# A change to a kernel

A Trainium2 kernel in Tile for eight cores. Each change is traced through the code before it is run; then its result is given, and at the end why.

## The inputs

From the reference program:

~~~python
D_MODEL = 1024
BATCH = 1
SEQ = 256
DEPTH = 2
MIX_WIDTH = D_MODEL
DN_HEAD_DIM = 128
DN_WIDTH = D_MODEL // 2
DN_HEADS = DN_WIDTH // DN_HEAD_DIM
SB_HEAD_DIM = 64
SB_WIDTH = MIX_WIDTH - DN_WIDTH
SB_HEADS = SB_WIDTH // SB_HEAD_DIM
CONV_K = 4
CHUNK = 64
SB_BLOCK = 128
D_FF = 2816
N_EXPERTS = 8
TOP_K = 2
D_FF_EXPERT = 3584
N_DENSE = (DEPTH + 1) // 2
N_MOE = DEPTH // 2
EPS = 1e-6
IN_SPLITS = (DN_WIDTH, DN_WIDTH, DN_WIDTH, DN_WIDTH, DN_HEADS, DN_HEADS, SB_WIDTH, SB_WIDTH, SB_WIDTH)
P_IN = sum(IN_SPLITS)
kernel_name = "hybrid_deltanet_stickbreaking_moe"
_drawn_inputs = setup_float32
def setup_float32(seed: int = 0) -> dict:
    key = jax.random.key(0)
    ks = jax.random.split(key, 19)
    def normal(k, shape, scale):
        return jax.random.normal(k, shape, jnp.float32) * scale
    def gain(k, shape):
        return 1.0 + 0.05 * jax.random.normal(k, shape, jnp.float32)
    x = normal(ks[0], (BATCH, SEQ, D_MODEL), 1.0)
    norm_mix_pre = gain(ks[1], (DEPTH, D_MODEL))
    norm_mix_post = gain(ks[2], (DEPTH, D_MODEL))
    norm_ffn_pre = gain(ks[3], (DEPTH, D_MODEL))
    norm_ffn_post = gain(ks[4], (DEPTH, D_MODEL))
    w_in = normal(ks[5], (DEPTH, D_MODEL, P_IN), D_MODEL ** -0.5)
    conv_w = normal(ks[6], (DEPTH, CONV_K, 3 * DN_WIDTH), CONV_K ** -0.5)
    dn_a_log = jnp.log(jax.random.uniform(ks[7], (DEPTH, DN_HEADS), jnp.float32, 1.0, 16.0))
    dt = jnp.exp(jax.random.uniform(ks[8], (DEPTH, DN_HEADS), jnp.float32, math.log(1e-3), math.log(1e-1)))
    dn_dt_bias = dt + jnp.log(-jnp.expm1(-dt))
    dn_norm_w = gain(ks[9], (DEPTH, DN_HEAD_DIM))
    sb_norm_w = gain(ks[10], (DEPTH, SB_HEAD_DIM))
    w_out = normal(ks[11], (DEPTH, MIX_WIDTH, D_MODEL), MIX_WIDTH ** -0.5)
    ffn_w_gate = normal(ks[12], (N_DENSE, D_MODEL, D_FF), D_MODEL ** -0.5)
    ffn_w_up = normal(ks[13], (N_DENSE, D_MODEL, D_FF), D_MODEL ** -0.5)
    ffn_w_down = normal(ks[14], (N_DENSE, D_FF, D_MODEL), D_FF ** -0.5)
    router_w = normal(ks[15], (N_MOE, D_MODEL, N_EXPERTS), D_MODEL ** -0.5)
    moe_w_gate = normal(ks[16], (N_MOE, N_EXPERTS, D_MODEL, D_FF_EXPERT), D_MODEL ** -0.5)
    moe_w_up = normal(ks[17], (N_MOE, N_EXPERTS, D_MODEL, D_FF_EXPERT), D_MODEL ** -0.5)
    moe_w_down = normal(ks[18], (N_MOE, N_EXPERTS, D_FF_EXPERT, D_MODEL), D_FF_EXPERT ** -0.5)
    return {"x": x, "norm_mix_pre": norm_mix_pre, "norm_mix_post": norm_mix_post,
            "norm_ffn_pre": norm_ffn_pre, "norm_ffn_post": norm_ffn_post, "w_in": w_in,
            "conv_w": conv_w, "dn_a_log": dn_a_log, "dn_dt_bias": dn_dt_bias, "dn_norm_w": dn_norm_w,
            "sb_norm_w": sb_norm_w, "w_out": w_out, "ffn_w_gate": ffn_w_gate, "ffn_w_up": ffn_w_up,
            "ffn_w_down": ffn_w_down, "router_w": router_w, "moe_w_gate": moe_w_gate,
            "moe_w_up": moe_w_up, "moe_w_down": moe_w_down}
def setup_float32(seed=0):
    import zlib
    import numpy as np
    out = dict(_drawn_inputs(seed))
    spreads = {}
    factors = {}
    for name, (base, spread) in spreads.items():
        noise = np.random.default_rng([zlib.crc32(name.encode()), seed]).standard_normal(out[name].shape)
        drawn = base * np.exp(spread * noise) if base else spread * noise
        out[name] = __import__('jax').numpy.asarray(drawn.astype(out[name].dtype))
    for name, factor in factors.items():
        out[name] = (out[name] * factor).astype(out[name].dtype)
    return out
def setup_inputs():
    return {k: jnp.asarray(v).astype(jnp.bfloat16) for k, v in setup_float32(0).items()}
~~~

## The kernel

This version passes the check below. Parts that the changes do not touch are left out, as marked.

~~~python
import math
from concourse import mybir
import concourse.bass as bass
from concourse.kernels.custom_comms.mesh import tile_mesh_einops_device
A = mybir.AluOpType
F = mybir.ActivationFunctionType
BF = mybir.dt.bfloat16
HF = mybir.dt.float16
FP = mybir.dt.float32
I32 = mybir.dt.int32
SYNC = mybir.DependencyInfo(mybir.DependencyClass.Sync, mybir.DependencyReason.DATA)
MESH = ("core_a", "core_b", "hbm")
GROUPS = [list(range(8))]
T = 256
D = 1024
NEG = -30000.0
EPS = 1e-6
FF = 3584
HSCALE = 1.0 / 16.0
def input_shard_spec():
    return {
        "ffn_w_gate": (None, None, MESH),
        "ffn_w_up": (None, None, MESH),
        "ffn_w_down": (None, MESH, None),
        "moe_w_gate": (None, MESH, None, None),
        "moe_w_up": (None, MESH, None, None),
        "moe_w_down": (None, MESH, None, None),
    }
class Kernel:
    def __init__(self, tc, ins, outs):
        self.tc, self.nc, self.ins, self.out = tc, tc.nc, ins, outs[0]
        self.uid = 0
    def nm(self, base):
        self.uid += 1
        return f"{base}_{self.uid}"
    TAGS = {
# ... lines 37 to 40 left out
    def sb(self, tag, shape, dt, pool=None):
        return (pool or self.mix).tile(shape, dt, name=self.nm(tag), tag=self.TAGS.get(tag, tag) if pool is None else tag)
    def ps(self, shape=(128, 512), dt=FP):
        return self.psum.tile(list(shape), dt, name=self.nm("ps"), tag="ps")
    def mm(self, out, lhsT, rhs, start, stop):
        return self.nc.tensor.matmul(out, lhsT, rhs, start=start, stop=stop)
    def warm(self, n, rhs):
        k, cols = rhs.partition_size(), rhs.free_size()
        for _ in range(n):
            self.mm(self.scr[:, 0:cols], self.ident16[0:k], rhs, True, True)
    def act(self, out, in_, func, **kw):
        return self.nc.scalar.activation(out=out, in_=in_, func=func, **kw)
    def tt(self, out, a, b, op, eng=None):
        return (eng or self.nc.vector).tensor_tensor(out=out, in0=a, in1=b, op=op)
    def ts(self, out, a, s1, s2, op0, op1=None, eng=None):
        kw = dict(out=out, in0=a, scalar1=s1, scalar2=s2, op0=op0)
        if op1 is not None:
            kw["op1"] = op1
        return (eng or self.nc.vector).tensor_scalar(**kw)
    def stt(self, out, a, s, b, op0, op1):
        return self.nc.vector.scalar_tensor_tensor(out=out, in0=a, scalar=s, in1=b, op0=op0, op1=op1)
    def cp(self, out, in_, eng=None):
        return (eng or self.nc.vector).tensor_copy(out=out, in_=in_)
    def a2a(self, out, in_):
        tile_mesh_einops_device(self.tc, out, in_, rearrange="R p S f -> S p R f", replica_groups=GROUPS)
    def ag(self, out, in_):
        tile_mesh_einops_device(self.tc, out, in_, repeat="R p f -> S p R f", replica_groups=GROUPS)
    def queue_moe(self):
        wg, wu, wd = (self.ins[k][0, 0] for k in ("moe_w_gate", "moe_w_up", "moe_w_down"))
        q = []
        half = FF // 2
        for h in range(2):
            for k in range(8):
                for dst, src in ((self.mg, wg), (self.mu, wu)):
                    t = dst[k][h]
                    if t is not None:
                        q.append((lambda t=t: t[:], src[k * 128:(k + 1) * 128, h * half:(h + 1) * half]))
        self.pref = q
        self.md = []
    def put_up(self, ap):
        k = self.late_up.pop(0)
        self.mu[k][1] = ap
        self.pref.append((lambda: ap, self.ins["moe_w_up"][0, 0][k * 128:(k + 1) * 128, FF // 2:]))
    def put_down(self, ap):
        k = len(self.md)
        self.md.append(ap)
        self.pref.append((lambda: ap, self.ins["moe_w_down"][0, 0][k * 128:(k + 1) * 128, :]))
    def slots(self, tags, ups, downs):
        half = FF // 2
        ts = [self.big.tile([128, half * ups + 1024 * downs], BF, name=self.nm("slot"), tag=t) for t in tags]
        for t in ts:
            for i in range(ups):
                self.put_up(t[:, half * i:half * i + half])
        for t in ts:
            for i in range(downs):
                self.put_down(t[:, half * ups + 1024 * i:half * ups + 1024 * i + 1024])
    def queue_late(self, pool):
        for i in range(len(self.late_up)):
            self.put_up(pool.tile([128, FF // 2], BF, name=f"mul{i}")[:])
        for i in range(28 - len(self.md)):
            self.put_down(pool.tile([128, 1024], BF, name=f"md{i}")[:])
    def prefetch(self, n, anchor=None):
        for _ in range(min(n, len(self.pref))):
            dst, src = self.pref.pop(0)
            i = self.nc.sync.dma_start(out=dst(), in_=src)
            if anchor is not None:
                self.tc.add_manual_dep(i.ins, anchor.ins.name, SYNC, reason="prefetch pacing")
    def load_win(self, l, extra=lambda: None, late=0):
        nc, big = self.nc, self.big
        w = self.big.tile([128, 8, 578], BF, name=f"win{l}", tag="win")
        src = self.ins["w_in"][l].rearrange("(k p) n -> p k n", p=128)
        p = self.pid_s
        ba = self.sb("ba8", [128, 8, 8], BF, self.const)
        h = p // 2
        loads = [(128, h * 128 + 512, 128), extra, None, (512, p * 64 + 3080, 64), (0, h * 128, 128), (256, p * 64 + 1024, 64),
                 (320, p * 64 + 1536, 64), (384, p * 64 + 2056, 64), (448, p * 64 + 2568, 64)]
        def column(col, off, n):
            return nc.sync.dma_start(out=w[:, :, col:col + n], in_=src[:, :, bass.ds(off, n)])
        for v in loads[:len(loads) - late]:
            if callable(v):
                v()
            elif v is None:
                nc.sync.dma_start(out=ba[:], in_=src[:, :, 2048:2056])
            else:
                column(*v)
        def rest(anchor):
            for v in loads[len(loads) - late:]:
                self.tc.add_manual_dep(column(*v).ins, anchor.ins.name, SYNC, reason="prefetch pacing")
        self.win_rest = rest
        hg = self.pid_g // 2
        nc.gpsimd.tensor_copy(out=w[:, :, 576:577], in_=ba[:, :, bass.ds(hg, 1)])
        nc.gpsimd.tensor_copy(out=w[:, :, 577:578], in_=ba[:, :, bass.ds(hg + 4, 1)])
        return w
    def load_wout(self, l, anchor=None):
        w = self.big.tile([128, 8, 1024], BF, name=f"wout{l}", tag="wout")
        src = self.ins["w_out"][l]
        for o in (0, 64):
            d = self.nc.sync.dma_start(out=w[o:o + 64], in_=src[8 * o:8 * o + 512, :].rearrange("(r p) n -> p r n", p=64))
            if anchor is not None:
                self.tc.add_manual_dep(d.ins, anchor.ins.name, SYNC, reason="prefetch pacing")
        return w
    def constants(self):
        nc, c = self.nc, self.const
        g = nc.gpsimd
        def t(name, n, dt):
            keep = name in ("ones", "eps", "identf", "ident", "ident16", "cf", "lnq")
            return (c if keep else self.mix).tile([128, n], dt, name=name, tag=name)
# ... lines 148 to 154 left out
        nc.vector.memset(zerof[:], 0.0)
        def sel(out, in_, cmp, fill, step=1, base=0, cm=-1, pat=None):
            g.affine_select(out=out, in_=in_, pattern=pat or [[step, 128]], compare_op=cmp, fill=fill, base=base,
                            channel_multiplier=cm)
        self.identf = t("identf", 128, FP)
        sel(self.identf[:], onef[:], A.is_equal, 0.0)
        self.ident = t("ident", 128, BF)
        g.tensor_copy(out=self.ident[:], in_=self.identf[:])
# ... lines 163 to 194 left out
    def constants2(self):
        mstr, b16 = self.late
        self.stt(self.mN16[:], mstr[:], -1.0, b16[:], A.mult, A.mult)
        self.stt(self.mNoff[:], mstr[:], -1.0, self.mN16[:], A.mult, A.subtract)
        self.ts(self.id16s[:], self.identf[:], 1.0 / HSCALE, None, A.mult)
    def params(self, prn):
        nc, ins = self.nc, self.ins
        self.prm = self.const.tile([128, 96], FP, name="prmT", tag="prmT")
        pt = self.ps((128, 1024), BF)
        nc.tensor.transpose(pt[:, 0:16], prn[:], self.ident[0:16, 0:16])
        self.cp(self.prm[:, 0:16], pt[:, 0:16])
    def params2(self):
        nc, ins = self.nc, self.ins
        prm = self.prm0
        s = nc.sync
        p, h = self.pid_s, self.pid_s // 2
        cw = ins["conv_w"].rearrange("l j n -> (l j) n")
        s.dma_start(out=prm[8:16, :], in_=cw[:, bass.ds(h * 128 + 512, 128)])
        s.dma_start(out=prm[0:8, :], in_=cw[:, bass.ds(h * 128, 128)])
        s.dma_start(out=prm[16:24, 0:64], in_=cw[:, bass.ds(p * 64 + 1024, 64)])
    def params3(self, prm):
        nc = self.nc
        pt = self.ps((128, 1024), BF)
        nc.tensor.transpose(pt[:, 0:32], prm[0:32, :], self.ident[0:32, 0:32])
        self.cp(self.prm[:, 64:88], pt[:, 0:24])
        self.ad = self.const.tile([128, 2, 2], FP, name="adc", tag="adc")
        hg = self.pid_g // 2
        for l in range(2):
            nc.gpsimd.tensor_copy(out=self.ad[:, :, l:l + 1], in_=self.ad8[:, :, bass.ds(hg + 4 * l, 1)])
        self.negA = self.const.tile([128, 2], FP, name="negA", tag="negA")
        self.act(self.negA[:], self.ad[:, 0, :], F.Exp)
        self.ts(self.negA[:], self.negA[:], -1.0, None, A.mult)
        self.diag = [self.make_diag(0, (None, nc.gpsimd, nc.gpsimd))]
    def params4(self):
        nc, ins = self.nc, self.ins
        prn = self.const.tile([64, 128], BF, name="prn2", tag="prn2")
        nc.gpsimd.memset(prn[:], 0.0)
        s, p = nc.sync, self.pid_s
        for i, k in enumerate(("norm_mix_post", "norm_ffn_pre", "norm_ffn_post")):
            s.dma_start(out=prn[16 * i:16 * i + 16, :], in_=ins[k].rearrange("l (c p) -> (l c) p", p=128))
        s.dma_start(out=prn[48:50, 0:64], in_=ins["dn_norm_w"][:, bass.ds((p % 2) * 64, 64)])
        s.dma_start(out=prn[48:50, 64:128], in_=ins["sb_norm_w"][:, :])
        s.dma_start(out=prn[50:52, 64:128], in_=ins["dn_norm_w"][:, bass.ds((p % 2) * 64, 64)])
        self.prn2 = prn
    def params5(self):
        prn, nc = self.prn2, self.nc
        pt = self.ps((128, 1024), BF)
        nc.tensor.transpose(pt[:, 0:64], prn[:], self.ident[0:64, 0:64])
        self.cp(self.prm[:, 16:64], pt[:, 0:48])
        self.cp(self.prm[:, 88:92], pt[:, 48:52])
    def make_diag(self, l, eng, anchor=None):
        dq = self.mix.tile([128, 4, 128], BF, name=f"dq{l}", tag="dq")
        dk = self.mix.tile([128, 4, 128], BF, name=f"dk{l}", tag="dk")
        dv = self.mix.tile([64, 4, 64], BF, name=f"dv{l}", tag="dv")
        r = 4 * l
        for (t, n, o), e in zip(((dk, 128, 72), (dq, 128, 64), (dv, 64, 80)), eng):
            for j in range(4):
                i = self.ts(t[:, j, :], self.ident[0:n, 0:n], self.prm[0:n, o + r + j:o + r + j + 1], None, A.mult, eng=e)
                if anchor is not None:
                    self.tc.add_manual_dep(i.ins, anchor.ins.name, SYNC, reason="after the exchange")
        return dq, dk, dv
    def rsqrt(self, out, in_, scale=1.0, post=None):
        t = self.sb("rsq%d" % in_.free_size(), [128, in_.free_size()], FP)
        n = in_.partition_size()
        self.act(t[0:n], in_, F.Ln, bias=self.eps[0:n, 0:1], scale=scale)
        return self.act(out, t[0:n], F.Exp, scale=-0.5)
    def colnorm(self, y):
        sq = self.sb("nsq", [128, 8, 32], BF)
        self.act(sq[:], y, F.Square)
        p = self.ps()
        for c in range(8):
            self.mm(p[:, 0:32], self.ones[:], sq[:, c, :], c == 0, c == 7)
        if self.scr is not None:
            self.warm(5, sq[:].rearrange("p c t -> p (c t)"))
        r = self.sb("nr", [128, 32], FP)
        self.rsqrt(r[:], p[:, 0:32], scale=1.0 / D)
        return r
    def wvec(self, row):
        return self.prm[:, row:row + 8].unsqueeze(2).to_broadcast([128, 8, 32])
    def residual(self, y, l, row):
        r = self.colnorm(y)
        yw = self.sb("yw", [128, 8, 32], FP)
        self.tt(yw[:], y, self.wvec(row + 8 * l), A.mult)
        self.tt(yw[:], yw[:], r[:].unsqueeze(1).to_broadcast([128, 8, 32]), A.mult)
        self.tt(self.x[:], self.x[:], yw[:], A.add)
    def prenorm(self, l, row, pool=None):
        r = self.colnorm(self.x[:])
        xw = self.sb("xw", [128, 8, 32], FP)
        self.tt(xw[:], self.x[:], self.wvec(row + 8 * l), A.mult)
        h = self.sb("hs", [128, 8, 32], HF, pool)
        self.tt(h[:], xw[:], r[:].unsqueeze(1).to_broadcast([128, 8, 32]), A.mult)
        return h
    def residual_prenorm(self, *a):
        with self.tc.manual_schedule(engines={mybir.EngineType.DVE}):
            return self.residual_prenorm_body(*a)
# ... lines 290 to 292 left out
        x, G = self.x, self.nc.gpsimd
# ... lines 294 to 340 left out
        self.anchor = self.tt(h[:], yw2[:], r2[:].unsqueeze(1).to_broadcast(b3), A.mult)
# ... lines 342 to 345 left out
    def gather_h(self, h):
        hr = self.sb("hr", [128, 8, 8, 32], HF, self.const)
        self.warm(21, self.warm_src)
        self.ag(hr[:].rearrange("p r c t -> p r (c t)"), h[:].rearrange("p c t -> p (c t)"))
        return (lambda c: hr[:, :, c, :]), hr
    def relayout(self, hr, pool=None):
        hc = self.sb("hc", [128, 8, 8, 32], HF, pool)
        v = hr[:].rearrange("p r c t -> p c r t")
        self.cp(hc[:, 0:5], v[:, 0:5])
        self.act(hc[:, 5:8], v[:, 5:8], F.Copy)
        return hc[:].rearrange("p c r t -> p c (r t)")
    def mixer(self, *a):
        E = mybir.EngineType
        with self.tc.manual_schedule(engines={E.PE, E.DVE}):
            return self.mixer_body(*a)
    def mixer_body(self, l, w, hmov, hstat, loads):
        nc, mm = self.nc, self.mm
        V, S, G = nc.vector, nc.scalar, nc.gpsimd
        dq, dk, dv = self.diag[l]
        def bc2(m):
            return m[:].unsqueeze(1).to_broadcast([128, 2, 128])
        def v2(ap):
            return ap.rearrange("p (b n) -> p b n", b=2)
        def tok(ap):
            return ap.rearrange("p (s t) -> p s t", s=8)
        def proj(out, off):
            for c in range(8):
                last = mm(out, w[:, c, off:off + 128], hmov(c), c == 0, c == 7)
            return last
# ... lines 375 to 380 left out
        def sig(n, tag, shape):
            e = self.sb(tag, shape, FP)
            def step(i, src=None):
                if i == 0:
                    self.act(e[:], src, F.Exp, scale=-1.0)
                elif i == 1:
                    self.act(e[:], e[:], F.Ln, bias=1.0)
                else:
                    return self.act(e[:], e[:], F.Exp, scale=-1.0)
            return e, step
        def copy(out, in_, scale=1.0):
            self.act(out, in_, F.Copy, scale=scale)
        evs = [copy, self.cp]
        ident16, ident = self.ident16, self.ident
        def level(n, cols, fill, between=lambda: None):
            out = self.sb(f"lv{n}", [128, 2, cols], HF)
            banks = [self.ps() for _ in range(2)]
            fill(0, banks[0])
            between()
            fill(1, banks[1])
            def evac(b):
                evs[b](out[:, b], banks[b][:, 0:cols])
            return out, evac
        def part_proj(out, off, cs):
            for c in cs:
                mm(out, w[:, c, off:off + 128], hmov(c), c == 0, c == 7)
# ... lines 407 to 476 left out
        pvz = self.scrpool.tile([128, 512], FP, name=self.nm("pvz"), tag="scr")
# ... lines 478 to 498 left out
        P = self.sb("P1", [128, 2, 128], HF)
# ... lines 500 to 510 left out
        def qconv(js):
            for j in js:
                mm(pcq[:, 0:256], dq[:, j, :], cq[:, 0, 1 + j:257 + j], j == 0, j == 3)
        qconv((0, 1))
        def lv1(b, p):
            mm(p[:, 0:128], Md[:, b], Nd[:, b], True, True)
            mm(p[:, 128:256], Nd[:, b], Md[:, b], True, True)
# ... lines 518 to 533 left out
        def lv2(b, p):
            N2, M2 = L1[:, b, 0:128], L1[:, b, 128:256]
            mm(p[:, 0:128], M2, N2, True, True)
            mm(p[:, 128:256], N2, M2, True, True)
            mm(p[:, 256:384], M2, P[:, b], True, False)
            mm(p[:, 256:384], ident16[:], P[:, b], False, True)
# ... lines 540 to 557 left out
        R = self.sb("R", [128, 2, 192], HF)
# ... lines 559 to 566 left out
        def lv3(b, p):
            N4, M4, P2 = L2[:, b, 0:128], L2[:, b, 128:256], L2[:, b, 256:384]
            mm(p[:, 0:128], N4, M4, True, True)
            mm(p[:, 128:256], M4, P2, True, False)
            mm(p[:, 128:256], ident16[:], P2, False, True)
# ... lines 572 to 586 left out
        def lv4(b, p):
            M8, P3 = L3[:, b, 0:128], L3[:, b, 128:256]
            mm(p[:, 0:128], M8, P3, True, False)
            mm(p[:, 0:128], ident16[:], P3, False, True)
# ... lines 591 to 604 left out
        def lv5(b, p):
            mm(p[:, 0:128], Mo[:, b], X[:, b], True, True)
            mm(p[:, 128:256], X[:, b], Mo[:, b], True, True)
            mm(p[:, 256:448], X[:, b], R[:, b], True, True)
# ... lines 609 to 616 left out
        def scores(t, last, which=(0, 1)):
            if 0 in which:
                mm(t[:, 0:256], skT[:, 0:128], sqT[:], True, False)
            if 1 in which:
                mm(t[:, 256:384], skT[:, 128:256], sqT[:, 128:256], False, False)
                mm(t[:, 0:128], ident[:], self.sneg[:], False, False)
                mm(t[:, 256:384], ident[:], self.sneg[:], False, last)
        scores(pz, True)
        def lv6(b, p):
            EN, EM, R1 = L5[:, b, 0:128], L5[:, b, 128:256], L5[:, b, 256:448]
            mm(p[:, 0:128], EM, EN, True, True)
            mm(p[:, 128:320], EN, R1, True, False)
            mm(p[:, 128:320], ident16[:], R1, False, True)
# ... lines 630 to 668 left out
        def tk(ap):
            return ap.rearrange("p (s t) -> p s t", s=4)
        def square(b, po):
            self.act(osq[0:64, 128 * b:128 * b + 128], po[0:64, 0:128], F.Square)
        def gated(b, po):
            self.tt(send[0:64, 4 * b:4 * b + 4, 0, :], tk(po[0:64, 0:128]), tk(zw[:, 128 * b:128 * b + 128]), A.mult)
        def stat(b):
            pos = self.ps()
            mm(pos[0:64, 0:128], self.ones[0:64, 0:64], osq[0:64, 128 * b:128 * b + 128], True, True)
            self.anchor = self.act(send[0:64, 4 * b:4 * b + 4, 1, :], tk(pos[0:64, 0:128]), F.Copy)
        zw = self.sb("zw", [64, 256], FP)
        S16s, S32s, pos = [], [], [None, None]
        gl = lambda n: eB[:, 64 * n + 63:64 * n + 64]
        rows = lambda n: slice(64 * (n % 2), 64 * (n % 2) + 64)
        def out(n):
            b, hh = n // 2, n % 2
            o = pos[b][0:64, 64 * hh:64 * hh + 64]
            q = slice(0, 64 + 64 * hh)
            mm(o, vn[q, b, :], aT[q, b, 64 * hh:64 * hh + 64], True, n == 0)
            if n:
                mm(o, S16s[n - 1][:], qd[:, 64 * n:64 * n + 64], False, True)
# ... lines 690 to 694 left out
            def put(t):
                if n == 0:
                    self.cp(t[:], pS[:, 0:64])
                else:
                    self.stt(t[:], S32s[-1][:], gl(n), pS[:, 0:64], A.mult, A.add)
# ... lines 700 to 702 left out
        def value(n):
            pvn = self.ps()
            mm(pvn[:, 0:64], wT[:, n // 2], S16s[-1][:], True, True)
            r = rows(n)
            self.stt(vn[r, n // 2, :], pvn[r, 0:64], na[r, n // 2:n // 2 + 1], u[r, n // 2, :], A.mult, A.add)
        def logw(t):
            mm(pr[:, 0:256], self.nrevtri[:], t[:, 0:256], False, False)
            mm(pr[:, 128:256], self.nones[:], t[:, 256:384], False, False)
            mm(pr[:, 256:384], self.nrevtri[:], t[:, 256:384], False, t is zl)
# ... lines 712 to 716 left out
        W = self.sb("W", [128, 384], HF)
# ... lines 718 to 728 left out
        pb = self.ps()
# ... lines 730 to 740 left out
        pos[0] = self.ps()
# ... lines 742 to 746 left out
        pos[1] = self.ps()
# ... lines 748 to 756 left out
        self.scr = self.scrpool.tile([128, 512], FP, name=self.nm("scr"), tag="scr")
        self.warm(8, osq[:])
        return send
    def outproj(self, l, send, w, n, more=lambda anchor: None):
        recv = self.sb("recv", [128, 8, 2, 32], FP)
        self.a2a(recv[:].rearrange("p r a t -> p r (a t)"), send[:].rearrange("p s a t -> p s (a t)"))
# ... lines 763 to 776 left out
        py = [self.ps() for _ in range(2)]
# ... lines 778 to 807 left out
    def reduce_scatter(self, part, rr, scale, pool=None):
        self.a2a(rr, part)
        if self.scr is not None:
            self.warm(15, part[:, 7, :])
        p = [self.ps() for _ in range(2)]
        ident = self.ident16 if scale == 1.0 else self.id16s
        v = rr if len(rr.shape) == 3 else None
        for i in range(2):
            for r in range(8):
                self.mm(p[i][:, 0:128], ident[:], v[:, r, 128 * i:128 * i + 128], r == 0, r == 7)
        return self.halves(p)
    def halves(self, p):
        return [t[:, 0:128].rearrange("p (c t) -> p c t", c=4) for t in p]
    def square_mul(self, y, sq, yw, w):
        def a(i):
            self.act(sq[:, 4 * i:4 * i + 4], y[i], F.Square)
        def v(i):
            self.tt(yw[:, 4 * i:4 * i + 4], y[i], w[:, 4 * i:4 * i + 4], A.mult)
        a(0)
        v(0)
        a(1)
        v(1)
    def colsum(self, p, src):
        for c in range(8):
            self.mm(p, self.ones[:], src[:, c, :], c == 0, c == 7)
    def ssq_x(self):
        sx = self.sb("nsx", [128, 8, 32], BF)
        self.act(sx[:], self.x[:], F.Square)
        self.pA = self.ps()
        self.colsum(self.pA[:, 0:32], sx)
    def moe(self, *a):
        E = mybir.EngineType
        with self.tc.manual_schedule(engines={E.PE, E.DVE}):
            return self.moe_body(*a)
    def moe_body(self, h, pool, psum):
        nc, tc, mm = self.nc, self.tc, self.mm
        V, S, G = nc.vector, nc.scalar, nc.gpsimd
        def sb(tag, shape, dt):
            return self.sb(tag, shape, dt, pool)
        self.queue_late(pool)
        t14 = pool.tile([128, 7168], BF, name="t14a", tag="t14")
        hr = self.hr2
        gu = [psum.tile([128, 2, 256], FP, name=f"gu{i}") for i in range(3)]
        yp = [psum.tile([128, 2, 256], FP, name=f"yp{i}") for i in range(4)]
        misc = psum.tile([128, 512], FP, name="misc")
        for t in gu:
            for i in range(2):
                mm(t[:, i, :], self.ident16[:], self.warm_src, True, True)
        xnat = self.xnat = sb("xn32", [64, 512], FP)
        pb = gu[2][0:64].rearrange("p a n -> p (a n)")
        for c in range(8):
            nc.tensor.transpose(pb[32 * (c // 4):32 * (c // 4) + 32, 128 * (c % 4):128 * (c % 4) + 128], self.x[:, c, :], self.identf[:])
        self.scr = yp[3][:].rearrange("p a n -> p (a n)")
        self.warm(5, h[:].rearrange("p c t -> p (c t)"))
        lg = misc[:, 0:18].rearrange("p (b e) -> p b e", b=2)
        hc = t14[:, 2048:4096].bitcast(HF).rearrange("p (c r t) -> p c r t", c=8, r=8)
        v = hr.rearrange("p r c t -> p c r t")
        self.prefetch(100, self.anchor2)
        self.cp(hc[:, 0:5], v[:, 0:5])
        self.act(hc[:, 5:8], v[:, 5:8], F.Copy)
        hc = t14[:, 2048:4096].bitcast(HF).rearrange("p (c t) -> p c t", c=8)
        def hs(c, b):
            return hc[:, c, 128 * b:128 * b + 128]
        for b in range(2):
            for c in range(8):
                mm(lg[:, b, :], hs(c, b), self.rw[:, c, :], c == 0, c == 7)
        ls = sb("ls", [128, 2, 9], FP)
        self.cp(ls[:], lg)
        m8 = sb("m8", [128, 2, 8], FP)
        for b in range(2):
            V.max(out=m8[:, b, :], in_=ls[:, b, 0:8])
        own = ls[:, :, 8]
        selh = sb("selh", [128, 2], BF)
        self.tt(selh[:], own, m8[:, :, 1], A.is_ge)
        def half(t, dt):
            return t[:].rearrange("p a n -> p (a n)").bitcast(dt)
        ptr = [half(yp[i], HF) for i in range(3)]
        hn = t14[:, 4096:6144].bitcast(HF).rearrange("p (b d) -> p b d", b=2)
        for c in range(8):
            nc.tensor.transpose(ptr[0][:, 128 * c:128 * c + 128], hs(c, 0), self.ident16[:])
        mm(misc[:, 32:33], self.stri[:], selh[:, 0:1], True, True)
        mm(misc[:, 33:34], self.stri[:], selh[:, 1:2], True, False)
        mm(misc[:, 33:34], self.ones[:], selh[:, 0:1], False, True)
        mm(misc[:, 34:35], self.ones[:], selh[:, 0:1], True, False)
        mm(misc[:, 34:35], self.ones[:], selh[:, 1:2], False, True)
        for c in range(8):
            nc.tensor.transpose(ptr[1 + c // 4][:, 128 * (c % 4):128 * (c % 4) + 128], hs(c, 1), self.ident16[:])
        d = sb("rd", [128, 2, 2], FP)
        sel = sb("sel", [128, 2], FP)
        self.tt(sel[:], own, m8[:, :, 1], A.is_ge)
        self.tt(d[:, 0, :], own, m8[:, :, 0], A.subtract)
        self.tt(d[:, 1, :], m8[:, :, 1], m8[:, :, 0], A.subtract)
        self.act(hn[:, 0, :], ptr[0], F.Copy)
        self.act(hn[:, 1, 0:512], ptr[1][:, 0:512], F.Copy)
        pos = sb("pos", [128, 3], FP)
        self.cp(pos[:], misc[:, 32:35])
        Pm = sb("Pm", [128, 2, 256], HF)
        for b in range(2):
            self.ts(Pm[:, b, :], self.iota[:], pos[:, b:b + 1], sel[:, b:b + 1], A.is_equal, A.mult, eng=(V, G)[b])
        self.cp(hn[:, 1, 512:1024], ptr[2][:, 0:512])
        self.warm(3, h[:].rearrange("p c t -> p (c t)"))
        ed = sb("red", [128, 2, 2], FP)
        self.act(ed[:], d[:], F.Exp)
        S.preload_act_table_set("silu_and_others")
        cnt = sb("cnt", [1, 1], I32)
        self.ts(cnt[:], pos[0:1, 2:3], 1.0, 256.0, A.max, A.min)
        xg = sb("xg", [128, 8, 256], BF)
        gate = sb("gate", [128, 2], FP)
        for c in range(8):
            yb = yp[(3, 2, 0, 1)[c // 2]] if c < 7 else None
            o = yb[:, c % 2, :] if c < 7 else misc[:, 0:256]
            for b in range(2):
                mm(o, hn[:, b, 128 * c:128 * c + 128], Pm[:, b, :], b == 0, b == 1)
            if c in (1, 5):
                self.cp(xg[:, c - 1:c + 1, :], yb[:])
            elif c == 3:
                self.act(xg[:, c - 1:c + 1, :], yb[:], F.Copy)
            elif c == 6:
                self.cp(xg[:, 6, :], o)
            elif c == 7:
                self.act(xg[:, 7, :], o, F.Copy)
            if c == 1:
                self.ts(ed[:, 1, :], ed[:, 1, :], 1.0, None, A.add)
                V.reciprocal(out=ed[:, 1, :], in_=ed[:, 1, :])
                self.tt(gate[:], ed[:, 0, :], ed[:, 1, :], A.mult)
                self.tt(gate[:], gate[:], sel[:], A.mult)
        self.cp(xnat[:], pb)
        Pg = sb("Pg", [128, 2, 256], BF)
        for b in range(2):
            self.ts(Pg[:, b, :], self.iota[:], pos[:, b:b + 1], gate[:, b:b + 1], A.is_equal, A.mult)
        reg = nc.tensor.shape_register(0)
        n = nc.tensor.value_load(cnt[0:1, 0:1], min_val=1, max_val=256)
        nc.tensor.move_shape([reg], [[(1, n)]])
        def dyn(ap):
            return ap.shape_from_register(reg)
        t14 = pool.tile([128, 7168], BF, name="t14b", tag="t14")
        hid = t14[:].rearrange("p (f n) -> p f n", f=28)
        PT = sb("PT", [128, 2, 256], BF)
        for f in range(28):
            t = gu[f % 3]
            h, o = f // 14, (f % 14) * 128
            for i, ws in ((0, self.mg), (1, self.mu)):
                for k in range(8):
                    mm(dyn(t[:, i, :]), ws[k][h][:, o:o + 128], dyn(xg[:, k, :]), k == 0, k == 7)
            sg = pool.tile([128, 256], BF, name=f"msg{f}", tag=f"msg{f % 3}")
            self.act(sg[:], t[:, 0, :], F.Silu)
            self.tt(hid[:, f, :], t[:, 1, :], sg[:], A.mult)
            if f == 4:
                mb = misc[:].bitcast(BF)
                for q in range(2):
                    for b in range(2):
                        nc.tensor.transpose(mb[:, 256 * q + 128 * b:256 * q + 128 * b + 128], Pg[:, b, 128 * q:128 * q + 128], self.ident[:])
                self.cp(PT[:], mb[:, 0:512].rearrange("p (q n) -> p q n", q=2))
        S.preload_act_table_set("natural_log_exp_and_others")
        bank = [yp[i] for i in (0, 2, 3, 1)]
        acc = [bank[c // 2][:, c % 2, :] for c in range(7)] + [gu[1][:, 0, :]]
        def down(c, f):
            mm(dyn(acc[c]), self.md[f][:, 128 * c:128 * c + 128], dyn(hid[:, f, :]), f == 0 and (c % 2 == 0 or c == 7),
               f == 27 and (c % 2 == 1 or c == 6))
        fo = 18
        for f in range(fo):
            for c in range(8):
                down(c, f)
        self.mw_close()
        fin = self.open_fin()
        yT = self.sb("xg", [128, 8, 256], BF, pool)
        t4 = self.sb("mtail", [128, 6144], BF, fin)
        yn = t4[:, 0:2048].rearrange("p (q d) -> p q d", q=2)
        part = t4[:, 2048:4096].bitcast(HF).rearrange("p (s c t) -> p s c t", s=8, c=8)
        ev = [lambda o, i: self.act(o, i, F.Copy), self.cp]
        def D(cs, e):
            for f in range(fo, 28):
                for c in cs:
                    down(c, f)
            if len(cs) == 2:
                ev[e](yT[:, cs[0]:cs[0] + 2, :], bank[cs[0] // 2][:])
            else:
                ev[e](yT[:, cs[0], :], acc[cs[0]])
        def TR(cs, t, e):
            pb = half(t, BF)
            m = len(cs)
            for i, c in enumerate(cs):
                for q in range(2):
                    nc.tensor.transpose(pb[:, 128 * (m * q + i):128 * (m * q + i) + 128], yT[:, c, 128 * q:128 * q + 128], self.ident[:])
            ev[e](yn[:, :, 128 * cs[0]:128 * cs[0] + 128 * m], pb[:, 0:256 * m].rearrange("p (q d) -> p q d", q=2))
        def SC(cs, o, e):
            for i, c in enumerate(cs):
                for q in range(2):
                    mm(o[:, 256 * i:256 * i + 256], yn[:, q, 128 * c:128 * c + 128], PT[:, q, :], q == 0, q == 1)
            m = len(cs)
            ev[e](part[:, :, cs[0]:cs[0] + m, :], o[:, 0:256 * m].rearrange("p (c s t) -> p s c t", c=m, s=8))
# ... lines 999 to 1015 left out
    def run(self):
        tc, nc, ins = self.tc, self.nc, self.ins
        self.pid_s = nc.sync.partition_id()
        self.pid_g = nc.gpsimd.partition_id()
        self.late_up = list(range(8))
        with tc.manual_schedule(engines={mybir.EngineType.Activation}), tc.tile_pool(name="const", bufs=1) as self.const:
            mw_cm = tc.tile_pool(name="mw", bufs=1, side="right")
            mw = mw_cm.__enter__()
            def wt(n, k, h):
                if n == "mu" and h == 1 and k in self.late_up:
                    return None
                return mw.tile([128, FF // 2], BF, name=f"{n}{k}_{h}")
            self.mg = [[wt("mg", k, h) for h in range(2)] for k in range(8)]
            self.mu = [[wt("mu", k, h) for h in range(2)] for k in range(8)]
            big_cm = tc.tile_pool(name="big", bufs=1)
            self.big = big_cm.__enter__()
            with (
                tc.tile_pool(name="mix", bufs=1) as self.mix,
                tc.tile_pool(name="scr", bufs=1, space=bass.MemoryType.PSUM) as self.scrpool,
                tc.tile_pool(name="ps", bufs=7, space=bass.MemoryType.PSUM) as self.psum,
# ... lines 1036 to 1039 left out
            with (
                tc.tile_pool(name="moe", bufs=1, reuse_waits="tile") as pool,
                tc.tile_pool(name="ps2", bufs=1, space=bass.MemoryType.PSUM, reuse_waits="tile") as ps2,
            ):
                self.mw_close = lambda: mw_cm.__exit__(None, None, None)
                fin_cm = tc.tile_pool(name="fin", bufs=1, side="right", reuse_waits="tile")
# ... lines 1046 to 1050 left out
    def front(self):
        tc, nc, ins = self.tc, self.nc, self.ins
# ... lines 1053 to 1056 left out
        prn = self.const.tile([16, 128], BF, name="prn", tag="prn")
        nc.gpsimd.dma_start(out=prn[:], in_=ins["norm_mix_pre"].rearrange("l (c p) -> (l c) p", p=128))
        ad = self.const.tile([128, 2, 8], BF, name="ad", tag="ad")
# ... lines 1060 to 1063 left out
        prm = self.prm0 = self.const.tile([32, 128], BF, name="prm", tag="prm")
# ... lines 1065 to 1067 left out
        self.scr = self.scrpool.tile([128, 512], FP, name=self.nm("scr"), tag="scr")
# ... lines 1069 to 1075 left out
        nc.vector.tensor_tensor_reduce(out=junk2[:, 512:1024], in0=xn[:, 1, 512:1024], in1=xn[:, 1, 512:1024], scale=1.0, scalar=0.0,
                                       op0=A.mult, op1=A.add, accum_out=ssx[:, 2:3])
        self.act(junk2[:, 0:512], xn[:, 1, 0:512], F.Square, accum_out=ssx[:, 1:2])
        self.tt(ssx[:, 1:2], ssx[:, 1:2], ssx[:, 2:3], A.add)
        r0 = self.sb("r0", [128, 2], FP)
        self.rsqrt(r0[:], ssx[:, 0:2], scale=1.0 / D)
        xs = self.sb("xs", [128, 2, 1024], HF)
        for b in range(2):
            self.ts(xs[:, b, :], xn[:, b, :], r0[:, b:b + 1], None, A.mult)
        hT = self.sb("hr", [128, 8, 256], HF, self.const)
        for q in range(4):
            pt = self.ps((128, 1024), HF)
# ... lines 1088 to 1091 left out
            for i in range(2):
                cc = 2 * q + i
                if q == 0 or (q == 2 and i == 0):
                    self.act(hT[:, cc, :], pt[:, 256 * i:256 * i + 256], F.Copy, scale=self.prm[:, cc:cc + 1])
                else:
                    self.ts(hT[:, cc, :], pt[:, 256 * i:256 * i + 256], self.prm[:, cc:cc + 1], None, A.mult)
        self.params3(prm)
        self.constants2()
        self.params4()
        xo = self.sb("xo", [32, 1024], BF)
        nc.sync.dma_start(out=xo[:], in_=ins["x"][0, bass.ds(self.pid_s * 32, 32), :])
        w_out = self.load_wout(0)
        wg = self.big.tile([128, 8, 352], BF, name="fwg", tag="fwg")
        wu = self.big.tile([128, 8, 352], BF, name="fwu", tag="fwu")
        wd = self.big.tile([128, 3, 1024], BF, name="fwd", tag="fwd")
        nc.sync.dma_start(out=wg[:], in_=ins["ffn_w_gate"][0].rearrange("(k p) n -> p k n", p=128))
        nc.sync.dma_start(out=wu[:], in_=ins["ffn_w_up"][0].rearrange("(k p) n -> p k n", p=128))
        nc.sync.dma_start(out=wd[:, 0:2, :], in_=ins["ffn_w_down"][0, 0:256, :].rearrange("(k p) n -> p k n", p=128))
        nc.sync.dma_start(out=wd[0:96, 2, :], in_=ins["ffn_w_down"][0, 256:352, :])
        self.queue_moe()
        def hook():
            self.params5()
            px = self.ps((128, 1024), BF)
            for c in range(8):
                nc.tensor.transpose(px[:, 32 * c:32 * c + 32], xo[:, 128 * c:128 * c + 128], self.ident[0:32, 0:32])
            self.x = self.sb("xT", [128, 8, 32], FP, self.const)
            self.cp(self.x[:], px[:, 0:256].rearrange("p (c t) -> p c t", c=8))
        self.hook = hook
        send = self.mixer(0, w_in, lambda c: hT[:, c, :], lambda c, b: hT[:, c, 128 * b:128 * b + 128], None)
        rwt = self.const.tile([128, 8, 9], BF, name="rw", tag="rw")
        rsrc = ins["router_w"][0].rearrange("(k p) e -> p k e", p=128)
        nc.sync.dma_start(out=rwt[:, :, 0:8], in_=rsrc)
        nc.gpsimd.tensor_copy(out=rwt[:, :, 8:9], in_=rwt[:, :, bass.ds(self.pid_g, 1)])
        self.rw = rwt
        w_in = self.load_win(1, late=4)
        y = self.outproj(0, send, w_out, 3, self.win_rest)
        h = self.residual_prenorm(y, 0, 16, 0, 32)
        self.diag.append(self.make_diag(1, [nc.gpsimd] * 3, self.anchor2))
        hmov, _ = self.gather_h(h)
        w_out = self.load_wout(1, self.anchor2)
# ... lines 1132 to 1150 left out
        onef = self.const.tile([128, 128], FP, name="onef2", tag="onef2")
        nc.vector.memset(onef[:], 1.0)
        self.stri = self.const.tile([128, 128], BF, name="stri", tag="stri")
        nc.gpsimd.affine_select(out=self.stri[:], in_=onef[:], pattern=[[1, 128]], compare_op=A.is_gt, fill=0.0, base=0,
                                channel_multiplier=-1)
        self.iota = self.const.tile([128, 256], FP, name="iota", tag="iota")
        nc.gpsimd.iota(self.iota[:], pattern=[[1, 256]], base=0, channel_multiplier=0, allow_small_or_imprecise_dtypes=True)
        return h
    def tail(self, *a):
        E = mybir.EngineType
        with self.tc.manual_schedule(engines={E.PE, E.DVE}):
            self.tail_body(*a)
    def tail_body(self, part, rr, pool, ps2):
# ... lines 1164 to 1167 left out
        self.ps = lambda shape=(128, 512), dt=FP: ps2.tile(list(shape), dt, name=self.nm("psf"), tag=next(banks))
# ... lines 1169 to 1181 left out
        xn = self.sb("xnat", [64, 512], BF)
        self.stt(xn[:], pt[:], r[:, 0:1], self.xnat[:], A.mult, A.add)
        xa = pool.tile([128, 4096], BF, name="xall", tag="xall")[0:64].rearrange("p (r d) -> p r d", r=8)
# ... lines 1185 to 1188 left out
def kernel(tc, ins, outs):
    Kernel(tc, ins, outs).run()
~~~

## The check

Each version is built for the chip and then run in the instruction-level simulator with its race detector on. The run must end, and the outputs must be finite and agree with the reference within bounds. A version can fail by a data race, a semaphore race, a deadlock, NaN or inf, wrong values, a read of memory that it has not written, or a refusal by the build. The simulator fills memory that was never written with NaN and refuses most reads of bytes that still belong to an earlier tile. Tile gives a tile its slot at its first write; tiles of one tag take their slots in the order in which the code first writes them, while other ready work may be reordered; a deadlock over slots is found when the kernel is built.

## Change 1, to the kernel above

~~~diff
--- before.py
+++ after.py
@@ -95,8 +95,10 @@
             for i in range(downs):
                 self.put_down(t[:, half * ups + 1024 * i:half * ups + 1024 * i + 1024])
     def queue_late(self, pool):
+        downs, self.pref = self.pref, []
         for i in range(len(self.late_up)):
             self.put_up(pool.tile([128, FF // 2], BF, name=f"mul{i}")[:])
+        self.pref += downs
         for i in range(28 - len(self.md)):
             self.put_down(pool.tile([128, 1024], BF, name=f"md{i}")[:])
     def prefetch(self, n, anchor=None):
@@ -131,10 +133,12 @@
         nc.gpsimd.tensor_copy(out=w[:, :, 576:577], in_=ba[:, :, bass.ds(hg, 1)])
         nc.gpsimd.tensor_copy(out=w[:, :, 577:578], in_=ba[:, :, bass.ds(hg + 4, 1)])
         return w
-    def load_wout(self, l, anchor=None):
+    def load_wout(self, l, anchor=None, between=lambda: None):
         w = self.big.tile([128, 8, 1024], BF, name=f"wout{l}", tag="wout")
         src = self.ins["w_out"][l]
         for o in (0, 64):
+            if o:
+                between()
             d = self.nc.sync.dma_start(out=w[o:o + 64], in_=src[8 * o:8 * o + 512, :].rearrange("(r p) n -> p r n", p=64))
             if anchor is not None:
                 self.tc.add_manual_dep(d.ins, anchor.ins.name, SYNC, reason="prefetch pacing")
@@ -227,15 +231,10 @@
         self.diag = [self.make_diag(0, (None, nc.gpsimd, nc.gpsimd))]
     def params4(self):
         nc, ins = self.nc, self.ins
-        prn = self.const.tile([64, 128], BF, name="prn2", tag="prn2")
-        nc.gpsimd.memset(prn[:], 0.0)
-        s, p = nc.sync, self.pid_s
-        for i, k in enumerate(("norm_mix_post", "norm_ffn_pre", "norm_ffn_post")):
-            s.dma_start(out=prn[16 * i:16 * i + 16, :], in_=ins[k].rearrange("l (c p) -> (l c) p", p=128))
+        prn, s, p = self.prn2, nc.sync, self.pid_s
         s.dma_start(out=prn[48:50, 0:64], in_=ins["dn_norm_w"][:, bass.ds((p % 2) * 64, 64)])
         s.dma_start(out=prn[48:50, 64:128], in_=ins["sb_norm_w"][:, :])
         s.dma_start(out=prn[50:52, 64:128], in_=ins["dn_norm_w"][:, bass.ds((p % 2) * 64, 64)])
-        self.prn2 = prn
     def params5(self):
         prn, nc = self.prn2, self.nc
         pt = self.ps((128, 1024), BF)
@@ -871,6 +870,7 @@
         for b in range(2):
             for c in range(8):
                 mm(lg[:, b, :], hs(c, b), self.rw[:, c, :], c == 0, c == 7)
+        self.cp(xnat[:], pb)
         ls = sb("ls", [128, 2, 9], FP)
         self.cp(ls[:], lg)
         m8 = sb("m8", [128, 2, 8], FP)
@@ -903,9 +903,8 @@
         self.cp(pos[:], misc[:, 32:35])
         Pm = sb("Pm", [128, 2, 256], HF)
         for b in range(2):
-            self.ts(Pm[:, b, :], self.iota[:], pos[:, b:b + 1], sel[:, b:b + 1], A.is_equal, A.mult, eng=(V, G)[b])
+            self.ts(Pm[:, b, :], self.iota[:], pos[:, b:b + 1], sel[:, b:b + 1], A.is_equal, A.mult)
         self.cp(hn[:, 1, 512:1024], ptr[2][:, 0:512])
-        self.warm(3, h[:].rearrange("p c t -> p (c t)"))
         ed = sb("red", [128, 2, 2], FP)
         self.act(ed[:], d[:], F.Exp)
         S.preload_act_table_set("silu_and_others")
@@ -913,28 +912,20 @@
         self.ts(cnt[:], pos[0:1, 2:3], 1.0, 256.0, A.max, A.min)
         xg = sb("xg", [128, 8, 256], BF)
         gate = sb("gate", [128, 2], FP)
-        for c in range(8):
-            yb = yp[(3, 2, 0, 1)[c // 2]] if c < 7 else None
-            o = yb[:, c % 2, :] if c < 7 else misc[:, 0:256]
-            for b in range(2):
-                mm(o, hn[:, b, 128 * c:128 * c + 128], Pm[:, b, :], b == 0, b == 1)
-            if c in (1, 5):
-                self.cp(xg[:, c - 1:c + 1, :], yb[:])
-            elif c == 3:
-                self.act(xg[:, c - 1:c + 1, :], yb[:], F.Copy)
-            elif c == 6:
-                self.cp(xg[:, 6, :], o)
-            elif c == 7:
-                self.act(xg[:, 7, :], o, F.Copy)
-            if c == 1:
-                self.ts(ed[:, 1, :], ed[:, 1, :], 1.0, None, A.add)
-                V.reciprocal(out=ed[:, 1, :], in_=ed[:, 1, :])
-                self.tt(gate[:], ed[:, 0, :], ed[:, 1, :], A.mult)
-                self.tt(gate[:], gate[:], sel[:], A.mult)
-        self.cp(xnat[:], pb)
+        out = [yp[i] for i in (3, 2, 0, 1)]
+        for b in range(2):
+            for c in range(8):
+                mm(out[c // 2][:, c % 2, :], hn[:, b, 128 * c:128 * c + 128], Pm[:, b, :], b == 0 and c % 2 == 0, b == 1 and c % 2 == 1)
+                if b == 1 and c % 2 == 1:
+                    i = c // 2
+                    (self.cp, lambda o, i: self.act(o, i, F.Copy))[i % 2](xg[:, 2 * i:2 * i + 2, :], out[i][:])
+        self.ts(ed[:, 1, :], ed[:, 1, :], 1.0, None, A.add, eng=G)
+        V.reciprocal(out=ed[:, 1, :], in_=ed[:, 1, :])
+        self.tt(gate[:], ed[:, 0, :], ed[:, 1, :], A.mult, eng=G)
+        self.tt(gate[:], gate[:], sel[:], A.mult, eng=G)
         Pg = sb("Pg", [128, 2, 256], BF)
         for b in range(2):
-            self.ts(Pg[:, b, :], self.iota[:], pos[:, b:b + 1], gate[:, b:b + 1], A.is_equal, A.mult)
+            self.ts(Pg[:, b, :], self.iota[:], pos[:, b:b + 1], gate[:, b:b + 1], A.is_equal, A.mult, eng=G)
         reg = nc.tensor.shape_register(0)
         n = nc.tensor.value_load(cnt[0:1, 0:1], min_val=1, max_val=256)
         nc.tensor.move_shape([reg], [[(1, n)]])
@@ -943,8 +934,10 @@
         t14 = pool.tile([128, 7168], BF, name="t14b", tag="t14")
         hid = t14[:].rearrange("p (f n) -> p f n", f=28)
         PT = sb("PT", [128, 2, 256], BF)
+        def ring(f):
+            return gu[f % 3] if f >= 24 else (gu + [yp[1]])[f % 4]
         for f in range(28):
-            t = gu[f % 3]
+            t = ring(f)
             h, o = f // 14, (f % 14) * 128
             for i, ws in ((0, self.mg), (1, self.mu)):
                 for k in range(8):
@@ -952,7 +945,7 @@
             sg = pool.tile([128, 256], BF, name=f"msg{f}", tag=f"msg{f % 3}")
             self.act(sg[:], t[:, 0, :], F.Silu)
             self.tt(hid[:, f, :], t[:, 1, :], sg[:], A.mult)
-            if f == 4:
+            if f == 7:
                 mb = misc[:].bitcast(BF)
                 for q in range(2):
                     for b in range(2):
@@ -964,7 +957,7 @@
         def down(c, f):
             mm(dyn(acc[c]), self.md[f][:, 128 * c:128 * c + 128], dyn(hid[:, f, :]), f == 0 and (c % 2 == 0 or c == 7),
                f == 27 and (c % 2 == 1 or c == 6))
-        fo = 18
+        fo = 23
         for f in range(fo):
             for c in range(8):
                 down(c, f)
@@ -1095,12 +1088,17 @@
                     self.act(hT[:, cc, :], pt[:, 256 * i:256 * i + 256], F.Copy, scale=self.prm[:, cc:cc + 1])
                 else:
                     self.ts(hT[:, cc, :], pt[:, 256 * i:256 * i + 256], self.prm[:, cc:cc + 1], None, A.mult)
+        prn2 = self.prn2 = self.const.tile([64, 128], BF, name="prn2", tag="prn2")
+        nc.gpsimd.memset(prn2[:], 0.0)
+        for i, k in enumerate(("norm_mix_post", "norm_ffn_pre", "norm_ffn_post")):
+            nc.gpsimd.dma_start(out=prn2[16 * i:16 * i + 16, :], in_=ins[k].rearrange("l (c p) -> (l c) p", p=128))
         self.params3(prm)
         self.constants2()
-        self.params4()
         xo = self.sb("xo", [32, 1024], BF)
-        nc.sync.dma_start(out=xo[:], in_=ins["x"][0, bass.ds(self.pid_s * 32, 32), :])
-        w_out = self.load_wout(0)
+        def small():
+            self.params4()
+            nc.sync.dma_start(out=xo[:], in_=ins["x"][0, bass.ds(self.pid_s * 32, 32), :])
+        w_out = self.load_wout(0, between=small)
         wg = self.big.tile([128, 8, 352], BF, name="fwg", tag="fwg")
         wu = self.big.tile([128, 8, 352], BF, name="fwu", tag="fwu")
         wd = self.big.tile([128, 3, 1024], BF, name="fwd", tag="fwd")
~~~

### Trace

1. The hunks, in order.
- `queue_late`: the pending list is set aside, the late ups are queued first, then the old list, then the downs.
- `load_wout`: a `between` callback runs before the `o = 64` half.
- `params4`: creation of `prn2`, its memset and its three norm loads leave. `front` now does them, with loads on the GpSimd queue. `params4` and the `xo` load move into `small`.
- `xnat` copy (from `gu[2]`): moved up, to after the router matmuls.
- `Pm`: both halves on VectorE. `warm(3, h)` is removed.
- Gather: b outer, c inner, banks `yp[3], yp[2], yp[0], yp[1]`, one start and one stop per bank. Chunk 7 leaves `misc` for `yp[1]`.
- Gate arithmetic and `Pg` move to GpSimd, except the reciprocal.
- Gate/up ring: four banks for f < 24, three afterwards. The `PT` block moves from f = 4 to f = 7.
- `fo`: 18 to 23.

2. `queue_late`. Does the reorder lose an entry or mismatch a weight index? `downs, self.pref = self.pref, []` keeps the old entries, `put_up` appends to the fresh list, and `self.pref += downs` puts the old ones back before the new downs. Indices come from `late_up.pop(0)` and `len(self.md)`, which the list order does not alter. Each lambda holds its own `ap` or its default `t`. Old entries keep their relative order, so tiles sharing a `big` tag are still first written in the old sequence. The `mul{i}` tiles are separately named and now lead on the SP queue.

3. Can that lead block for ever? `mul{i}` may need space of earlier mix tiles. Their readers are earlier mixer and norm work, and the matmuls on `self.warm_src`, which come before `self.prefetch(100, self.anchor2)` in the code and need none of the late weights. The old entries are up and down weights, read only in the f loop and `down`. No instruction that releases a mix tile is seen to read them. Where slots are queued lies in left-out lines; nothing printed forms a cycle.

4. `prn2`. Who writes before the first read? `nc.gpsimd.memset(prn2[:], 0.0)` covers 64 rows, three loads cover rows 0 to 47 (`16 * i:16 * i + 16`, each `[2, 1024]` viewed as 16 x 128, bf16 to bf16), and `small` fills parts of rows 48 to 51. `self.prn2` is bound before `load_wout(0, between=small)` calls `params4`. Rows 48 to 51 are written by SP after a GpSimd memset. This is a cross-engine overwrite of one tile, and Tile puts the semaphore there. `params5` reads it later, in the hook. A plain load from GpSimd is legal by the Trainium skill's DMA page; `prn` uses the same form.

5. `small`. The loop `for o in (0, 64)` calls it once, at o = 64. `xo` is created before, and the hook's transposes read it afterwards. `load_wout(1, self.anchor2)` gets the empty default.

6. `xnat`. `pb` is `gu[2][0:64]`, filled by eight transposes: c = 0..3 to rows 0 to 31, c = 4..7 to rows 32 to 63, 128 columns each, so all 64 x 512 are written. `gu[2]` is next written at f = 2. The copy's read of `gu[2]` waits only for earlier TensorE work. Closed.

7. Gather, first trips. b = 0, c = 0: `yp[3][:, 0, :]`, start true. The bits of the whole 2 KiB bank clear (`[128, 2, 256]` fp32 is exactly one bank). c = 1: `yp[3][:, 1, :]`, start false; bits clear, so it overwrites. Does any second start come in this bank before b = 1? c = 2, 4, 6 start in `yp[2]`, `yp[0]`, `yp[1]`, each a different bank. b = 1, c = 0: start false, bits set, adds. c = 1: adds, stop true, then evacuation i = 0. Last, c = 7: adds into `yp[1][:, 1, :]`, evacuation i = 3. The Trainium skill's PSUM page allows this: first_mm only on the first matmul in the bank, groups on disjoint columns.

8. Do these banks still hold wanted data? `ptr` lies in `yp[0..2]`. `hn[:, 0, :]` is copied from `ptr[0]`, `hn[:, 1, 0:512]` from `ptr[1]`, `hn[:, 1, 512:1024]` from `ptr[2]`, all earlier in the code and before the gather's writes. The b = 0 pass at c = 2 waits for the VectorE copy out of `yp[2]`, which follows the `Pm` work in that queue. That wait can be met without any gather result. `yp[3]` held only warm-up output.

9. The evacuation call: `(self.cp, lambda o, i: ...)[i % 2](xg[:, 2 * i:2 * i + 2, :], out[i][:])`. The index is evaluated outside the lambda; inside, `i` is the AP. Shapes are `[128, 2, 256]` on both sides. i = 0..3 fills xg chunks 0 to 7.

10. GpSimd operands. `ed`, `gate`, `sel`, `pos`, `iota`, `Pg` are all SBUF tiles; `pos` was copied out of `misc`. No PSUM operand reaches GpSimd. The chain is ACT Exp, GpSimd add, VectorE reciprocal, GpSimd multiplies, `Pg`. The reciprocal holds VectorE until the GpSimd add, which needs only Exp, whose input `d` VectorE made earlier. No loop. Each crossing is a tile dependency. `Pg` is per partition, so no other Q7 core's partitions are read.

11. The ring. f = 0, 1, 2, 3 take `gu[0]`, `gu[1]`, `gu[2]`, `yp[1]`. f = 4 takes `gu[0]`. f = 12 takes `gu[0]`, f = 23 `yp[1]`, then f = 24..27 `gu[0], gu[1], gu[2], gu[0]`; f = 24 follows f = 20 on `gu[0]`. Reuse waits for the Silu and multiply reads of four steps before. `msg{f % 3}` recycles every three steps, with its reader earlier in VectorE order.

12. Is there unwritten PSUM in `yp[1]`? `dyn` writes only n columns, yet `self.act(sg[:], t[:, 0, :], F.Silu)` reads 256. `gu` was pre-filled by `warm_src`. `yp[1]` was not, but the gather wrote all 512 fp32 columns (c = 6 and c = 7) before f = 3. The change that moved c = 7 out of `misc` makes this so. Columns from n up have zero `Pm`, hence are finite zeros. The same holds when `down` later leaves columns from n up in `yp[1]`, and `PT` rows there are zero.

13. `down` reusing banks. `acc[6]` is `yp[1][:, 0, :]`; its first write at f = 0 follows f = 23's readers. `acc[7]` is `gu[1][:, 0, :]`, last used at f = 25. Start flags: c = 6 by evenness, c = 7 by name. f = 0..22 run in the first loop, 23..27 in `D`, which uses `range(fo, 28)`, so stop at f = 27 lies in `D`. The `D` calls themselves are left out.

14. `PT` at f = 7. `misc` columns 0 to 255 are overwritten after `lg` and columns 32 to 34 have been read; all 512 bf16 columns that are copied are transposed into first. `PT` is read in `SC`, later. `Pg` has no wait on any f step. Removing the c = 7 gather from `misc` leaves no reader behind.

15. Weighing. No fault was found. The riskiest new access is the full-width read of `yp[1]` after a short dynamic write, closed by `mm(out[c // 2][:, c % 2, :], ...)`, which writes both halves of that bank beforehand. What remains is slot timing for the reordered prefetches, in lines left out. The forecast is that the version passes.

Verdict before the run: it passes the check (chance of passing: 85 in 100).

### Result

The version passed the check.

## Why change 1 passed

A near version read memory that it had not written, or went out of bounds:

~~~text
concourse.bass_interp.WorkerFailure: Worker process crashed during simulation: 1 (exit code 1), 2 (exit code 1), 3 (exit code 1), 4 (exit code 1), 5 (exit code 1), 6 (exit code 1), 7 (exit code 1), 8 (exit code 1)
Worker 1 raised RuntimeError: Attempt to read data for psum tensor yp1_1963 (id: 137) accessed memory that's potentially conflicting with
- ps_169_1040 (line 44, id: 63)
- ps_281_1580 (line 44, 
~~~

From that version to this one:

~~~diff
--- before.py
+++ after.py
@@ -232,13 +232,8 @@
     def params4(self):
         nc, ins = self.nc, self.ins
-        prn = self.const.tile([64, 128], BF, name="prn2", tag="prn2")
-        nc.gpsimd.memset(prn[:], 0.0)
-        s, p = nc.sync, self.pid_s
-        for i, k in enumerate(("norm_mix_post", "norm_ffn_pre", "norm_ffn_post")):
-            s.dma_start(out=prn[16 * i:16 * i + 16, :], in_=ins[k].rearrange("l (c p) -> (l c) p", p=128))
+        prn, s, p = self.prn2, nc.sync, self.pid_s
         s.dma_start(out=prn[48:50, 0:64], in_=ins["dn_norm_w"][:, bass.ds((p % 2) * 64, 64)])
         s.dma_start(out=prn[48:50, 64:128], in_=ins["sb_norm_w"][:, :])
         s.dma_start(out=prn[50:52, 64:128], in_=ins["dn_norm_w"][:, bass.ds((p % 2) * 64, 64)])
-        self.prn2 = prn
     def params5(self):
         prn, nc = self.prn2, self.nc
@@ -918,8 +913,5 @@
         xg = sb("xg", [128, 8, 256], BF)
         gate = sb("gate", [128, 2], FP)
-        out = []
-        for i in range(4):
-            yb = yp[(3, 2, 0, 1)[i]][:] if i < 3 else misc[:].rearrange("p (a n) -> p a n", a=2)
-            out.append(yb)
+        out = [yp[i] for i in (3, 2, 0, 1)]
         for b in range(2):
             for c in range(8):
@@ -927,5 +919,5 @@
                 if b == 1 and c % 2 == 1:
                     i = c // 2
-                    (self.cp, lambda o, i: self.act(o, i, F.Copy))[i % 2](xg[:, 2 * i:2 * i + 2, :], out[i])
+                    (self.cp, lambda o, i: self.act(o, i, F.Copy))[i % 2](xg[:, 2 * i:2 * i + 2, :], out[i][:])
         self.ts(ed[:, 1, :], ed[:, 1, :], 1.0, None, A.add, eng=G)
         V.reciprocal(out=ed[:, 1, :], in_=ed[:, 1, :])
@@ -1097,4 +1089,8 @@
                 else:
                     self.ts(hT[:, cc, :], pt[:, 256 * i:256 * i + 256], self.prm[:, cc:cc + 1], None, A.mult)
+        prn2 = self.prn2 = self.const.tile([64, 128], BF, name="prn2", tag="prn2")
+        nc.gpsimd.memset(prn2[:], 0.0)
+        for i, k in enumerate(("norm_mix_post", "norm_ffn_pre", "norm_ffn_post")):
+            nc.gpsimd.dma_start(out=prn2[16 * i:16 * i + 16, :], in_=ins[k].rearrange("l (c p) -> (l c) p", p=128))
         self.params3(prm)
         self.constants2()
~~~

The place most likely to break is the new fourth ring bank, `yp[1]`. At f = 3 the gate and up matmuls write it through `dyn(t[:, i, :])`, only n columns, while `self.act(sg[:], t[:, 0, :], F.Silu)` and the multiply read all 256. The columns from n up, which these matmuls do not write, must already have been written as `yp[1]`.

`out = [yp[i] for i in (3, 2, 0, 1)]` keeps this right. Gather chunks 6 and 7 go to `out[3]`, which is `yp[1]`, halves 0 and 1, 256 fp32 columns each, so the whole bank is written before f = 3.

The near version differs there: `misc[:].rearrange("p (a n) -> p a n", a=2)` took chunks 6 and 7. `yp[1]` then held only `ptr[1][:, 0:512]`, four transposes of 128 fp16 columns, 1024 of the bank's 2048 bytes. In fp32 columns that is 0 to 255, the first half; columns 256 to 511, the up half, were written only as far as n. Its message names a read of `yp1_1963` conflicting with earlier `ps_…` tiles: bytes past n still belonged to them. The message does not name the instruction, but the printed code leaves one first candidate, the multiply's `t[:, 1, :]` at f = 3: the reads of `yp[1]` before it, the copy out of `ptr[1]` and the Silu, stay in the first half, which the transposes had filled. The rule comes from the check and the message: most reads of bytes still held by an earlier tile are refused. The other differing lines move `prn2` and do not touch `yp[1]`.

On a chip. No chip run of this version is shown, and a pass in the simulator leaves that open.

The trace in hindsight. The forecast was right. Step 12 decided it: the gather's move into `yp[1]` fills all 512 fp32 columns before f = 3. Step 12's "the same holds when `down` later leaves columns from n up" was not counted for every bank, but `yp[0]`, `yp[2]`, `yp[3]` are also filled by the gather and `gu[1]` by the warm matmuls. One detail is false: step 11 says that reuse waits for the reads "of four steps before", but f = 27 takes `gu[0]` three steps after f = 24; the wait for the earlier reads is there all the same, so the forecast does not change. Step 3 rested on left-out lines about slots; the pass settles that the build found no deadlock. Step 13 left the `D` calls unseen; the pass covers their values.

To carry over. When a PSUM tile joins a ring that is written with a register-sized width and read at full width, check that an earlier full-width write under that tile's name covers every column, both halves, before the first such read.
